# A change to a kernel

A Trainium2 kernel in Tile for eight cores. Each change is traced through the code before it is run; then its result is given, and at the end why.

## The inputs

From the reference program:

~~~python
D_MODEL = 2048
BATCH = 1
SEQ = 256
DEPTH = 1
RMS_EPS = 1e-6
ATTN_HEADS = 16
ATTN_HEAD_DIM = 128
Q_LORA = 512
KV_LORA = 256
IDX_HEADS = 16
IDX_DIM = 64
INDEX_TOPK = 256
Q_BLOCK = 128
SSM_EXPAND = 2
SSM_INNER = SSM_EXPAND * D_MODEL
SSM_HEAD_DIM = 64
SSM_HEADS = SSM_INNER // SSM_HEAD_DIM
SSM_GROUPS = 8
SSM_HEADS_PER_GROUP = SSM_HEADS // SSM_GROUPS
SSM_STATE = 128
SSM_CONV = 4
SSM_CONV_DIM = SSM_INNER + 2 * SSM_GROUPS * SSM_STATE
SSM_CHUNK = 256
PEER_HEADS = 8
PEER_NKEYS = 128
PEER_EXPERTS = PEER_NKEYS * PEER_NKEYS
PEER_KEY_DIM = 128
PEER_TOPK = 16
PEER_BLOCK = 128
IN_WIDTHS = (Q_LORA, KV_LORA, IDX_DIM, IDX_HEADS, SSM_INNER, SSM_CONV_DIM, SSM_HEADS, D_MODEL, D_MODEL)
IN_WIDTH = sum(IN_WIDTHS)
IN_OFFSETS = tuple(int(o) for o in np.cumsum(IN_WIDTHS)[:-1])
kernel_name = "hybrid_dsa_mamba2_peer_block"
~~~

The reference program's inputs, by name, type and shape, before any split over the cores:

~~~text
x: bfloat16 [1, 256, 2048]
g_norm1: bfloat16 [1, 2048]
w_in: bfloat16 [1, 2048, 15248]
g_cq: bfloat16 [1, 512]
g_ckv: bfloat16 [1, 256]
w_uq: bfloat16 [1, 512, 2048]
w_ukv: bfloat16 [1, 256, 4096]
g_qn: bfloat16 [1, 128]
g_kn: bfloat16 [1, 128]
w_iq: bfloat16 [1, 512, 1024]
w_o_attn: bfloat16 [1, 2048, 2048]
conv_w: bfloat16 [1, 4, 6144]
conv_b: bfloat16 [1, 6144]
dt_bias: bfloat16 [1, 64]
a_log: bfloat16 [1, 64]
d_skip: bfloat16 [1, 64]
g_ssm: bfloat16 [1, 4096]
w_o_ssm: bfloat16 [1, 4096, 2048]
w_out: bfloat16 [1, 2048, 2048]
g_norm2: bfloat16 [1, 2048]
w_peer_q: bfloat16 [1, 2048, 2048]
peer_keys: bfloat16 [1, 8, 2, 128, 128]
peer_u: bfloat16 [1, 16384, 2048]
peer_v: bfloat16 [1, 16384, 2048]
~~~

## The kernel

This version passes the check below. Parts that the changes do not touch are left out, as marked.

~~~python
import ml_dtypes
import numpy as np
from concourse import bass, mybir
BF = mybir.dt.bfloat16
F32 = mybir.dt.float32
U32 = mybir.dt.uint32
ALU = mybir.AluOpType
ACT = mybir.ActivationFunctionType
AX = mybir.AxisListType
G8 = [list(range(8))]
EIGHT = ("core_a", "core_b", "hbm")
EPS = 1e-6
NEG = -1.0e30
SENT = -3.0e38
KB = 1024
# ... lines 16 to 29 left out
        for tt in range(2):
# ... lines 31 to 51 left out
def kernel(tc, ins, outs):
    nc = tc.nc
    V, S, P, T, SY = nc.vector, nc.scalar, nc.gpsimd, nc.tensor, nc.sync
# ... lines 55 to 59 left out
    with tc.manual_schedule(engines={mybir.EngineType.PE, mybir.EngineType.DVE, mybir.EngineType.Activation, mybir.EngineType.Pool}), tc.sbuf_pool(name="small", bufs=1) as sm, tc.sbuf_pool(name="arena", bufs=1) as ar, \
            tc.psum_pool(name="pa", bufs=3) as ppa, tc.psum_pool(name="pf", bufs=5) as ppf:
        def at(shape, dtype, off, name, bufs=1):
            return ar.tile(shape, dtype, name=name, offset=off, bufs=bufs)
        def pa(shape, dtype=F32):
            return ppa.tile(shape, dtype, name="pa", tag="pa")
        def pf(shape, dtype=F32):
            return ppf.tile(shape, dtype, name="pf", tag="pf")
# ... lines 68 to 74 left out
        class Region:
            def __init__(self, lo, hi):
                self.cur, self.hi = lo, hi
            def __call__(self, shape, dtype, name, bufs=1):
# ... lines 79 to 81 left out
                assert self.cur <= self.hi, (name, self.cur, self.hi)
# ... lines 83 to 86 left out
        def ld(out, in_, depth=3, behind=None):
            i = SY.dma_start(out=out, in_=in_).ins
            if behind is not None:
# ... lines 90 to 94 left out
            chain.append(i)
            return i
        RA = Region(0, 64 * KB)
        RM = Region(152 * KB, 184 * KB)
# ... lines 99 to 105 left out
        call = [RA([128, 848], F32, f"call{tt}") for tt in range(2)]
        constb = sm.tile([128, constb_np.shape[1]], BF, name="constb")
        S.dma_start(out=constb[:, 0:256], in_=constb_d[:, 0:256])
# ... lines 109 to 115 left out
        for tt in range(2):
# ... lines 117 to 119 left out
        S.dma_start(out=vecs[0:16, :], in_=ins["g_norm1"][0, :].rearrange("(k p) -> k p", p=128))
# ... lines 121 to 126 left out
        S.activation(warm[:], onesb[:], ACT.Exp)
        mhalf = sm.tile([128, 8], F32, name="mhalf")
        V.memset(mhalf[:], -0.5)
# ... lines 130 to 142 left out
        P.dma_start(out=vecs[36:40, :], in_=cw[0, :, bass.ds(pid * 128 + 4096, 128)])
        P.dma_start(out=vecs[40:41, :], in_=cb[0:1, bass.ds(pid * 128 + 4096, 128)])
        P.dma_start(out=vecs[41:45, :], in_=cw[0, :, bass.ds(pid * 128 + 5120, 128)])
        P.dma_start(out=vecs[45:46, :], in_=cb[0:1, bass.ds(pid * 128 + 5120, 128)])
# ... lines 147 to 149 left out
        P.dma_start(out=vecs[32:36, :], in_=cb[0, bass.ds(pid * 512, 512)].rearrange("(c p) -> c p", p=128))
        g2b = sm.tile([128, 2], BF, name="g2b")
        P.dma_start(out=vecs[46:50, :], in_=ins["g_cq"][0, :].rearrange("(c p) -> c p", p=128))
        P.dma_start(out=vecs[50:52, :], in_=ins["g_ckv"][0, :].rearrange("(c p) -> c p", p=128))
        e1_block = tc.collective(replica_groups=G8, shared_outs=[call[tt][:].rearrange("p (r c) -> p r c", r=8) for tt in range(2)], sems=1)
# ... lines 155 to 160 left out
        cdiag0 = RM.cur
        cdiag = RM([128, 6, 4, 128], BF, "cdiag")
        dch = RM([128, 256], BF, "dch")
        V.memset(dch[:], 0.0)
        cins = [RM([128, 259], BF, f"cin{i}") for i in range(6)]
        for i in range(6):
            V.memset(cins[i][:, 0:3], 0.0)
        bct = RM([128, 2, 256], BF, "bct")
        xsT = RM([128, 4, 256], BF, "xsT")
# ... lines 170 to 187 left out
        hT = at([128, 16, 256], BF, 144 * KB, "hT")
# ... lines 189 to 192 left out
        xb = [[pf([128, 8, 128], BF) for _ in range(2)] for _ in range(2)]
        for tt in range(2):
            for k in range(16):
                T.transpose(xb[tt][k // 8][:, k % 8, :], xt[tt][:, k * 128:(k + 1) * 128], identb)
            if tt == 0:
# ... lines 198 to 202 left out
                V.tensor_copy(g1b[:], gps[:].unsqueeze(2).to_broadcast([128, 16, 2]))
                V.tensor_copy(g1T[:], gps[:])
                S.activation(junk[:], xt[0][:], ACT.Square, accum_out=ssq[:, 0:1])
        def gmul(k):
            pair = lambda t: t[:, k].rearrange("p k (c u) -> p k c u", u=2)
            V.tensor_tensor(pair(wgh), pair(wc), g1b[:, k].unsqueeze(2).to_broadcast([128, 8, 53, 2]), ALU.mult)
            for h in range(2):
                kh = slice(k.start + 4 * h, k.start + 4 * h + 4)
                P.tensor_tensor(wgf[:, kh], wc[:, kh], g1T[:, kh].unsqueeze(2).to_broadcast([128, 4, 106]), ALU.mult)
        def hts(lo, hi):
            for k in range(lo, hi):
                V.tensor_scalar(hT[:, k, :], xT[:, k, :], g1T[:, k:k + 1], None, ALU.mult)
# ... lines 215 to 220 left out
        S.activation(junk2[:], xt[1][:], ACT.Square, accum_out=ssq[:, 1:2])
        V.tensor_tensor(wgl[:, 8:12], wgf[:, 8:12], wgh[:, 8:12], ALU.subtract)
        ms = sm.tile([128, 2], F32, name="ms")
        V.tensor_scalar(ms[:], ssq[:], 1.0 / 2048, EPS, ALU.mult, ALU.add)
        V.tensor_tensor(wgl[:, 12:16], wgf[:, 12:16], wgh[:, 12:16], ALU.subtract)
        lat = [pa([128, 106]) for _ in range(2)]
        vps = pf([128, 52], BF)
# ... lines 228 to 231 left out
        rst = sm.tile([128, 2], F32, name="rst")
        P.tensor_tensor(rst[:], ms[:], mhalf[:, 0:2], ALU.pow)
# ... lines 234 to 236 left out
        def cdiags(*ii, eng=None):
            for i in ii:
                for j in range(4):
                    if eng is None:
                        S.activation(cdiag[:, i, j, :], identb, ACT.Copy, scale=vT[:, ccol(i, j):ccol(i, j) + 1])
# ... lines 242 to 244 left out
        def htsa(lo, hi):
            for k in range(lo, hi):
                S.activation(hT[:, k, :], xT[:, k, :], ACT.Copy, scale=g1T[:, k:k + 1])
        htsa(11, 13)
        def bcast_diag(col2, eng=None):
            diag = sm.tile([128, 2, 128], F32, name="diag")
            for tt in range(2):
                if eng is None:
                    V.tensor_scalar(diag[:, tt, :], ident, col2[:, tt:tt + 1], None, ALU.mult)
                else:
                    eng.activation(diag[:, tt, :], ident, ACT.Copy, scale=col2[:, tt:tt + 1])
# ... lines 256 to 261 left out
        for tt in range(2):
            gate_e1 = V.tensor_scalar(cm[tt][:], lat[tt][:], rst[:, tt:tt + 1], None, ALU.mult)
        call8 = [call[tt][:].rearrange("p (r c) -> p r c", r=8) for tt in range(2)]
        e1.wait_inc(e1.sems[0], sum(e1.remote_dma_broadcast_einops(call8[tt], cm[tt][:], remote_sem=e1.sems[0], repeat="R p f -> S p R f") for tt in range(2)), acquire=call8)
        e1_block.__exit__(None, None, None)
        dg = bcast_diag(rst, S)
# ... lines 268 to 286 left out
        for nm, n in (("g_qn", 128), ("g_kn", 128), ("g_ssm", 512), ("d_skip", 8)):
            rv[nm] = rowv[:, o:o + n]
            rows.append((rv[nm], ins[nm][0:1, :].to_broadcast([128, n])))
            o += n
        xown = RM([128, 2, 256], BF, "xown")
        rows.append((xown[:], x_d[0, :, bass.ds(pid * 256, 256)].rearrange("(t p) c -> p t c", p=128)))
        wz = [at([128, 8, 512], BF, (88 + 8 * i) * KB, f"wz{i}") for i in range(2)]
        big = [(wuq[:], ins["w_uq"][0].rearrange("(k p) c -> p k c", p=128)), (wukv[:], ins["w_ukv"][0].rearrange("(k p) c -> p k c", p=128))]
        for i in range(4):
            big.append((wz[i // 2][:, 4 * (i % 2):4 * (i % 2) + 4, :], w_in[0, 512 * i:512 * i + 512, bass.ds(pid * 512 + 848, 512)].rearrange("(k p) c -> p k c", p=128)))
# ... lines 297 to 309 left out
            for g in range(4):
                ld(un[j][32 * g:32 * g + 32], ins["peer_u"][0, j * 128:(j + 1) * 128, 512 * g:512 * g + 512].rearrange("(m k) d -> k m d", k=32),
                   depth=8, behind=behind)
        def utrans(*jj):
            for j in jj:
                uT[j] = at([128, 8, 128, 2], BF, int((nat[j - 1] if j else 28) * KB), f"uT{j}")
                src = un[j][:].rearrange("p m d -> p (m d)").bitcast(U32).rearrange("p (m h b i) -> p m b h i", m=4, h=2, b=8)
                dst = uT[j][:].rearrange("p b e z -> p (b e z)").bitcast(U32).rearrange("p (b m k) -> p m b k", b=8, m=4)
                for m in range(4):
                    V.transpose(dst[:, m], src[:, m])
        uload(0)
        uload(1)
        woa = at([128, 16, 256], BF, 80 * KB, "woa")
        for q in range(2):
            ld(woa[:, 8 * q:8 * q + 8, :], ins["w_o_attn"][0, 1024 * q:1024 * q + 1024, :].rearrange("(k p) c -> p k c", p=128), depth=8 if q == 0 else 5)
        def proj(i, lo=0, hi=16, b=None):
            if b is None:
                b = pf([128, 256])
            for k in range(lo, hi):
                lw = wbc[i - 4][:, k, :] if i >= 4 else wxs[i // 2][:, k, (i % 2) * 128:(i % 2 + 1) * 128]
                T.matmul(b[:], lhsT=lw, rhs=hT[:, k, :], start=(k == 0), stop=(k == 15))
            return b
        def cin(i, b):
            V.tensor_tensor(cins[i][:, 3:259], b[:], rstb[:], ALU.mult)
        def conv(i):
            c = pf([128, 256])
            for j in range(4):
                T.matmul(c[:], lhsT=cdiag[:, i, j, :], rhs=cins[i][:, j:j + 256], start=(j == 0), stop=(j == 3))
            return c
        def silu(i, c):
            cc = ccol(i, 4)
            S.activation(bct[:, i - 4, :] if i >= 4 else xsT[:, i, :], c[:], ACT.Silu, bias=vT[:, cc:cc + 1])
        def table(func):
            S.activation(warm[:], onesb[:], func)
        def cqscale(cc, hi=True, lo=True):
            d, g, b = (cqT, gqc, cqp[cc // 2][:, cc % 2, :]) if cc < 4 else (ckT, gkc, ckp[:, cc - 4, :])
            c = cc % 4
            if hi:
                S.activation(d[0][:, c, :], b, ACT.Copy, scale=g[:, c:c + 1])
            if lo:
                V.scalar_tensor_tensor(d[1][:, c, :], b, g[:, c:c + 1], d[0][:, c, :], ALU.mult, ALU.subtract)
        def ctrans(c0):
            b = (pf if c0 < 512 else pa)([128, 2, 256])
            for c in range(2):
                for tt in range(2):
                    T.transpose(b[:, c, tt * 128:(tt + 1) * 128], call[tt][:, c0 + c * 128:c0 + (c + 1) * 128], ident)
            return b
        p0 = proj(0)
        rbp = bcast_mm(dg)
        rstb = sm.tile([128, 256], F32, name="rstb")
        V.tensor_copy(rstb[:], rbp[:])
        cin(0, p0)
        dtp = pf([128, 2, 8])
        dtk = sm.tile([128, 2, 8], F32, name="dtk")
        for tt in range(2):
            for k in range(16):
                T.matmul(dtp[:, tt, :], lhsT=hT[:, k, tt * 128:(tt + 1) * 128], rhs=wdt[:, k, :], start=(k == 0), stop=(k == 15))
        for tt in range(2):
            V.tensor_scalar(dtk[:, tt, :], dtp[:, tt, :], rst[:, tt:tt + 1], None, ALU.mult)
        p1 = proj(1, 0, 8)
        cdiags(0, eng=V)
        def convp(i):
            t = [at([128, 256], F32, (130 + j) * KB, f"cp{i}_{j}") for j in range(4)]
            for j in range(4):
                S.activation(t[j][:], cins[i][:, j:j + 256], ACT.Copy, scale=vT[:, ccol(i, j):ccol(i, j) + 1])
            P.tensor_tensor(t[0][:], t[0][:], t[1][:], ALU.add)
            P.tensor_tensor(t[2][:], t[2][:], t[3][:], ALU.add)
            P.tensor_tensor(t[0][:], t[0][:], t[2][:], ALU.add)
            return t[0]
        ssc = sm.tile([128, 2, 2], F32, name="ssc")
        cj = RA([128, 512], BF, "cj")
        rsc = sm.tile([128, 2], F32, name="rsc")
        epsr = sm.tile([128, 2, 4], F32, name="epsr")
        WG = Region(WG0, WG0 + 18 * KB)
        cqT = [WG([128, 4, 256], BF, f"cqT{i}") for i in range(2)]
        ckT = [WG([128, 2, 256], BF, f"ckT{i}") for i in range(2)]
        kxT = [WG([128, 256], BF, f"kxT{i}") for i in range(2)]
        kx2 = [WG([128, 2, 64], F32, f"kx2_{tt}") for tt in range(2)]
        csf = WG([128, 4, 32], F32, "csf")
        csT = [RA([128, 4, 32], BF, f"csT{i}") for i in range(2)]
# ... lines 390 to 395 stand in the diff
                            cqp[q][:].rearrange("p c (t n) -> p c t n", t=2)[:, :, :, bass.ds(pid * 16, 16)],
                            gqc[:, 2 * q:2 * q + 2].unsqueeze(2).unsqueeze(3).to_broadcast([128, 2, 2, 16]), ALU.mult)
        V.tensor_copy(csT[0][:], csf[:])
        V.tensor_tensor(csT[1][:], csf[:], csT[0][:], ALU.subtract)
        kxp = pa([128, 256])
        for tt in range(2):
            T.transpose(kxp[:, tt * 128:(tt + 1) * 128], kx2[tt][:].rearrange("p a c -> p (a c)"), ident)
        dtt = pf([8, 256])
        for tt in range(2):
            T.transpose(dtt[:, tt * 128:(tt + 1) * 128], dtk[:, tt, :], ident)
        wb = pa([128, 16])
        for tt in range(2):
            T.matmul(wb[:], lhsT=selx[:, tt, :], rhs=call[tt][:, 832:848], start=(tt == 0), stop=(tt == 1))
        proj(1, 8, 16, p1)
        hvf = sm.tile([8, 4], F32, name="hvf")
        V.tensor_copy(dcm[:, 1, :], dtt[:])
        S.copy(kxT[0][:], kxp[:])
        V.tensor_tensor(kxT[1][:], kxp[:], kxT[0][:], ALU.subtract)
        for cc in range(4):
            cqscale(cc)
        P.tensor_copy(hvf[:, 0:2], hv[:])
        wm = sm.tile([128, 2, 2, 4], F32, name="wm")
        w4 = sm.tile([128, 4], F32, name="w4")
# ... lines 419 to 424 stand in the diff
            for i in range(2):
                for k in range(4):
                    T.matmul(qb[:, h, :], lhsT=wiq[:, k, h * 128:(h + 1) * 128], rhs=csT[i][:, k, :], start=(n == 0), stop=(n == 7))
                    n += 1
        qiT = [RA([128, 8, 32], BF, f"qiT{i}") for i in range(2)]
        S.copy(qiT[0][:], qb[:])
        V.tensor_tensor(qiT[1][:], qb[:], qiT[0][:], ALU.subtract)
        p2 = proj(2, 0, 8)
        S.activation(hvf[:, 2:3], hvf[:, 1:2], ACT.Exp)
        S.activation(dcm[:, 2, :], dcm[:, 1, :], ACT.Abs, bias=hvf[:, 0:1])
        S.activation(dcm[:, 2, :], dcm[:, 2, :], ACT.Exp, scale=-1.0)
        P.tensor_scalar(dcm[:, 3, :], dcm[:, 1, :], hvf[:, 0:1], 0.0, ALU.add, ALU.max)
        nat[6], nat[7] = wuqo, RA.cur / KB
        rls = [RA([128, 256], F32, f"rl{i}") for i in range(2)] + [at([128, 256], F32, (128 + i) * KB, f"rl{2 + i}") for i in range(2)]
        def ilogits(i):
            z, g = i // 2, i % 2
            b = pa([128, 256])
            for n, (a, kk) in enumerate(((0, 0), (1, 0), (0, 1))):
                T.matmul(b[:], lhsT=qiT[a][64 * z:64 * z + 64, 4 * g:4 * g + 4, :].rearrange("p h q -> p (h q)"), rhs=kxT[kk][64 * z:64 * z + 64, :], start=(n == 0), stop=(n == 2))
            V.tensor_scalar(rls[i][:], b[:], 0.0, w4[:, i:i + 1], ALU.max, ALU.mult)
        ilogits(0)
        ilogits(1)
        cdiags(1, eng=V)
        cin(1, p1)
        proj(2, 8, 16, p2)
        ilogits(2)
        ilogits(3)
        c0 = conv(0)
        c1 = conv(1)
        V.tensor_tensor(rls[0][:], rls[0][:], rls[1][:], ALU.add)
        V.tensor_tensor(rls[2][:], rls[2][:], rls[3][:], ALU.add)
        V.tensor_tensor(rls[0][:], rls[0][:], rls[2][:], ALU.add)
        S.activation(dcm[:, 2, :], dcm[:, 2, :], ACT.Ln, bias=1.0)
        table(ACT.Silu)
        silu(0, c0)
        silu(1, c1)
        cin(2, p2)
        p3 = proj(3, 0, 8)
        scp = pa([32, 256])
        T.matmul(scp[:], lhsT=fold, rhs=rls[0][:], start=True, stop=True)
        work = RA([32, 256], F32, "work")
        m8 = sm.tile([32, 8], F32, name="m8")
        V.scalar_tensor_tensor(work[:], nonc, NEG, scp[:], ALU.mult, ALU.add)
        proj(3, 8, 16, p3)
        P.tensor_tensor(dcm[:, 0, :], dcm[:, 2, :], dcm[:, 3, :], ALU.add)
        P.tensor_scalar(dcm[:, 2, :], dcm[:, 0, :], hvf[:, 2:3], -1.0, ALU.mult, ALU.mult)
        def topk():
            for _ in range(8):
                V.max(m8[:], work[:])
                yield
                V.match_replace(work[:], m8[:], work[:], SENT)
                yield
        tk = topk()
        def step(n=1):
            for _ in range(n):
                next(tk, None)
        a2 = convp(2)
        silu(2, a2)
        step(3)
        V.tensor_tensor_scan(dcm[:, 1, :], dcm[:, 4, :], dcm[:, 2, :], 0.0, ALU.mult, ALU.add)
        V.tensor_copy(dch[0:8, :], dcm[:, 1, :])
        P.tensor_tensor(dcm[:, 2, :], dcm[:, 1, :], dch[0:8, :], ALU.subtract)
        dcl = RA([8, 256], BF, "dcl")
        P.tensor_copy(dcl[:], dcm[:, 2, :])
        P.tensor_tensor(dch[64:72, :], dcm[:, 2, :], dcl[:], ALU.subtract)
        S.copy(dch[32:40, :], dcl[:])
        step(1)
        cin(3, p3)
        step(2)
        ckp = ctrans(512)
        p4 = proj(4)
        cin(4, p4)
        step(1)
        cqscale(4)
        step(1)
        cqscale(5)
        step(1)
        dps = pf([128, 2, 2, 8])
        for tt in range(2):
            for w in range(2):
                T.transpose(dps[:, tt, w, :], dcm[:, w, tt * 128:(tt + 1) * 128], ident[0:8, 0:8])
# ... lines 506 to 520 stand in the diff
        m01 = RA([32, 256], BF, "m01")
# ... lines 522 to 547 stand in the diff
        cbs = RM([128, 3, 128], BF, "cbs")
        S.copy(cbs[:], cbp[:])
        ex = sm.tile([128, 2, 8], F32, name="ex")
        V.tensor_tensor(ex[:, 0, :], c0b[:], dct[:, 0, 1, :], ALU.subtract)
        V.tensor_tensor(ex[:, 1, :], dct[:, 1, 1, :], c0b[:], ALU.subtract)
        S.activation(ex[:], ex[:], ACT.Exp)
        gq = sm.tile([128, 128], F32, name="gq")
        V.tensor_scalar(gq[:], rv["g_qn"], 128.0 ** -0.5, None, ALU.mult)
        V.tensor_tensor(ex[:, 0, :], ex[:, 0, :], dct[:, 0, 0, :], ALU.mult)
        ss8 = sm.tile([128, 2, 4], F32, name="ss8")
        qkn0 = RA.cur
        qkn = [RA([128, 4, 128], F32, f"qkn{tt}") for tt in range(2)]
        vv = RA([128, 2, 2, 128], BF, "vv")
        rs8 = sm.tile([128, 2, 4], F32, name="rs8")
        def qkv(tt):
            qp = pa([128, 2, 128])
            n = 0
            for i in range(2):
                for k in range(4):
                    T.matmul(qp[:].rearrange("p j d -> p (j d)"), lhsT=cqT[i][:, k, tt * 128:(tt + 1) * 128], rhs=wuq[:, k, :], start=(n == 0), stop=(n == 7))
                    n += 1
            kp = pf([128, 2, 2, 128])
            n = 0
            for i in range(2):
                for k in range(2):
                    kv = slice(0, 2 - i)
                    T.matmul(kp[:, :, kv, :], lhsT=ckT[i][:, k, tt * 128:(tt + 1) * 128], rhs=wukv[:, k, :].rearrange("p (j a d) -> p j a d", j=2, a=2)[:, :, kv, :], start=(n == 0), stop=(n == 3))
                    n += 1
            return qp, kp
        def qkss(tt, qp, kp):
            for j in range(2):
                S.activation(cj[:, 0:128], qp[:, j, :], ACT.Square, accum_out=ss8[:, tt, j:j + 1], scale=128.0 ** -0.5)
            for j in range(2):
                S.activation(cj[:, 0:128], kp[:, j, 0, :], ACT.Square, accum_out=ss8[:, tt, 2 + j:3 + j], scale=128.0 ** -0.5)
            S.activation(vv[:, tt], kp[:, :, 1, :], ACT.Copy, scale=rsc[:, tt:tt + 1])
            V.tensor_tensor(rs8[:, tt, :], ss8[:, tt, :], epsr[:, tt, :], ALU.add)
            P.tensor_tensor(rs8[:, tt, :], rs8[:, tt, :], mhalf[:, 0:4], ALU.pow)
        def qknorm(tt, qp, kp):
            for j in range(2):
                V.scalar_tensor_tensor(qkn[tt][:, j, :], qp[:, j, :], rs8[:, tt, j:j + 1], gq[:], ALU.mult, ALU.mult)
            for j in range(2):
                V.scalar_tensor_tensor(qkn[tt][:, 2 + j, :], kp[:, j, 0, :], rs8[:, tt, 2 + j:3 + j], rv["g_kn"], ALU.mult, ALU.mult)
        qk0 = qkv(0)
        wd = [RM([128, 8, 128], BF, f"wd{tt}") for tt in range(2)]
        V.tensor_tensor(wd[0][:], dec[:, 0], cbs[:, 0:1, :].to_broadcast([128, 8, 128]), ALU.mult)
        qk1 = qkv(1)
        V.tensor_tensor(wd[1][:], dec[:, 1], cbs[:, 1:2, :].to_broadcast([128, 8, 128]), ALU.mult)
        qkss(0, *qk0)
        qknorm(0, *qk0)
# ... lines 597 to 611 stand in the diff
                b = pf([128, 256])
            for k in range(lo, hi):
                T.matmul(b[:], lhsT=wg[i // 2][:, k, (i % 2) * 128:(i % 2 + 1) * 128], rhs=hT[:, k, :], start=(k == 0), stop=(k == 15))
            return b
        def gtanh(i, b):
            V.tensor_tensor(thg[:, i, :], b[:], rstb[:], ALU.mult)
            S.activation(thg[:, i, :], thg[:, i, :], ACT.Tanh, scale=0.5)
        qkT = [RA([128, 4, 256], BF, f"qkT{i}") for i in range(2)]
        assert RA.cur <= 60 * KB, RA.cur / KB
        def qkt(w):
            b = pa([128, 2, 256])
            for j in range(2):
                for tt in range(2):
                    T.transpose(b[:, j, tt * 128:(tt + 1) * 128], qkn[tt][:, 2 * w + j, :], ident)
            S.copy(qkT[0][:, 2 * w:2 * w + 2, :], b[:])
            V.tensor_tensor(qkT[1][:, 2 * w:2 * w + 2, :], b[:], qkT[0][:, 2 * w:2 * w + 2, :], ALU.subtract)
        ssy = sm.tile([128, 2], F32, name="ssy")
        RZ = Region(128 * KB, 136 * KB)
        y2 = [RZ([128, 512], F32, f"y2_{tt}") for tt in range(2)]
        yj = RZ([128, 512], F32, "yj")
        msy = sm.tile([128, 2], F32, name="msy")
        rsy = sm.tile([128, 2], F32, name="rsy")
        RY = Region(cdiag0, cdiag0 + 6 * KB)
        ysT = [RY([128, 4, 128], BF, f"ysT{tt}") for tt in range(2)]
        yns = [RY([128, 512], BF, f"yn{tt}") for tt in range(2)]
        def yout(tt):
            yp = pf([128, 512])
            for h in range(8):
                T.matmul(yp[:, h * 64:(h + 1) * 64], lhsT=wd[tt][:, h, :], rhs=xdt[tt][:, h, :], start=(h == 0), stop=False)
            T.matmul(yp[:], lhsT=identb, rhs=xd[tt][:].rearrange("p h e -> p (h e)"), start=False, stop=True)
            return yp
        def ysq(tt):
            S.activation(yj[:], y2[tt][:], ACT.Square, accum_out=ssy[:, tt:tt + 1])
        def ypow(tt):
            V.tensor_scalar(msy[:, tt:tt + 1], ssy[:, tt:tt + 1], 1.0 / 512, EPS, ALU.mult, ALU.add)
            P.tensor_tensor(rsy[:, tt:tt + 1], msy[:, tt:tt + 1], mhalf[:, 0:1], ALU.pow)
        def ynorm(tt):
            V.scalar_tensor_tensor(yns[tt][:], y2[tt][:], rsy[:, tt:tt + 1], rv["g_ssm"], ALU.mult, ALU.mult)
        def ytrans(tt):
            b = pf([128, 4, 128], BF)
            for c in range(4):
                T.transpose(b[:, c, :], yns[tt][:, c * 128:(c + 1) * 128], identb)
            return S.copy(ysT[tt][:], b[:])
        atT = sm.tile([128, 2, 256], BF, name="atT")
        lg = [at([128, 2, 256], F32, qkn0 + tt * 2 * KB, f"lg{tt}") for tt in range(2)]
        pb = [at([128, 2, 256], BF, WG0 + (10 + tt) * KB, f"pb{tt}") for tt in range(2)]
        mx = [sm.tile([128, 3, 2], F32, name=f"mx{tt}") for tt in range(2)]
        def attout(tt):
            pT = at([128, 2, 2, 128], BF, WG0 + (8 + tt) * KB, f"pT{tt}")
            tb = pa([128, 2, 2, 128], BF)
            for j in range(2):
                for st in range(tt + 1):
                    T.transpose(tb[:, j, st, :], pb[tt][:, j, st * 128:(st + 1) * 128], identb)
            S.copy(pT[:, :, 0:tt + 1, :], tb[:, :, 0:tt + 1, :])
            return pT
        def attout2(tt, pT):
            ob = pa([128, 2, 128])
            for j in range(2):
# ... lines 670 to 676 stand in the diff
        xdt = [at([128, 8, 64], BF, (140 + st) * KB, f"xdt{st}") for st in range(3)]
        xd = [RM([128, 8, 64], BF, f"xd{st}") for st in range(2)]
        for st in range(2):
            xp = pf([128, 512], BF)
            for c in range(4):
                T.transpose(xp[:, c * 128:(c + 1) * 128], xsT[:, c, st * 128:(st + 1) * 128], identb)
            S.copy(xtok[st][:].rearrange("p h e -> p (h e)"), xp[:])
        qknorm(1, *qk1)
        for st in range(2):
            V.tensor_tensor(xdt[st][:], xtok[st][:], dct[:, st, 0, :].unsqueeze(2).to_broadcast([128, 8, 64]), ALU.mult)
            P.tensor_tensor(xd[st][:], xtok[st][:], rv["d_skip"].unsqueeze(2).to_broadcast([128, 8, 64]), ALU.mult)
        V.tensor_tensor(xdt[2][:], xtok[0][:], ex[:, 0, :].unsqueeze(2).to_broadcast([128, 8, 64]), ALU.mult)
        keys = sm.tile([128, 2, 128], BF, name="keys")
        ld(keys[:], ins["peer_keys"][0, 0].rearrange("c k d -> k c d"))
        for j in range(2, 5):
            uload(j)
        aall = at([128, 8, 512], BF, WG0, "aall")
        sall = at([128, 8, 2, 4, 128], BF, 12 * KB, "sall")
        with tc.collective(replica_groups=G8, shared_outs=[aall[:], sall[:, :, 0], sall[:, :, 1]], sems=3, stream="m") as cc:
            def e3a():
                n = cc.remote_dma_broadcast_einops(aall[:], atT[:].rearrange("p j t -> p (j t)"), remote_sem=cc.sems[2], repeat="R p f -> S p R f")
                cc.wait_inc(cc.sems[2], n, acquire=[aall[:]])
            def e3(tt):
# ... lines 700 to 713 stand in the diff
                b = pa([128, 2, 256])
                for j in range(2):
                    for n, (a, kk) in enumerate(((0, 0), (1, 0), (0, 1))):
                        T.matmul(b[:, j, 0:sl], lhsT=qkT[a][:, j, tt * 128:(tt + 1) * 128], rhs=qkT[kk][:, 2 + j, 0:sl], start=(n == 0), stop=(n == 2))
                lgb.append(b)
            for tt in range(2):
                sl = 128 * (tt + 1)
                V.scalar_tensor_tensor(lg[tt][:, :, 0:sl], mall[:, tt:tt + 1, 0:sl].to_broadcast([128, 2, sl]), NEG, lgb[tt][:, :, 0:sl], ALU.mult, ALU.add)
                V.tensor_reduce(mx[tt][:, 0, :], lg[tt][:, :, 0:sl], AX.X, ALU.max, negate=True)
                for j in range(2):
                    S.activation(lg[tt][:, j, 0:sl], lg[tt][:, j, 0:sl], ACT.Exp, bias=mx[tt][:, 0, j:j + 1], accum_out=mx[tt][:, 1, j:j + 1])
            def probs(tt):
                sl = 128 * (tt + 1)
                V.reciprocal(mx[tt][:, 2, :], mx[tt][:, 1, :])
                for j in range(2):
                    V.tensor_scalar(pb[tt][:, j, 0:sl], lg[tt][:, j, 0:sl], mx[tt][:, 2, j:j + 1], None, ALU.mult)
            yp0 = yout(0)
            yp1 = yout(1)
# ... lines 732 to 738 stand in the diff
            yo = at([128, 8, 64], F32, dcmo, "yo")
            yof = yo[:].rearrange("p h e -> p (h e)")
            V.tensor_tensor(yo[:], op[:], ex[:, 1, :].unsqueeze(2).to_broadcast([128, 8, 64]), ALU.mult)
            pT0, pT1 = attout(0), attout(1)
# ... lines 743 to 749 stand in the diff
            gate(1, 8, 16, g1)
            e3a()
            ysq(1)
            ypow(1)
            gtanh(0, g0)
            ytrans(0)
            e3(0)
            ynorm(1)
            gtanh(1, g1)
            g2_ = gate(2)
            gate_e3 = ytrans(1)
            e3(1)
        gtanh(2, g2_)
        utrans(1)
        g3 = gate(3)
        gtanh(3, g3)
        utrans(2)
        xTown = sm.tile([128, 2, 2, 128], BF, name="xTown")
        xps = pf([128, 2, 2, 128], BF)
        for tt in range(2):
            xz = xown[:, tt, :].rearrange("p (c z) -> p z c", z=2)
            for z in range(2):
                T.transpose(xps[:, tt, z, :], xz[:, z, :], identb)
        S.copy(xTown[:], xps[:])
        wout = at([128, 16, 256], BF, 176 * KB, "wout")
        for q in range(2):
            ld(wout[:, 8 * q:8 * q + 8, :], ins["w_out"][0, 1024 * q:1024 * q + 1024, :].rearrange("(k p) c -> p k c", p=128), depth=8, behind=gate_e3 if q == 0 else None)
        wpq = at([128, 16, 256], BF, 168 * KB, "wpq")
        wpqv = ins["w_peer_q"][0].rearrange("(r b i z) c -> r i b (z c)", r=8, b=8, i=16)
        uload(5)
        def ldwpq(r, behind=None):
            ld(wpq[16 * r:16 * r + 16].rearrange("p (b z) c -> p b (z c)", z=2), wpqv[r], depth=8, behind=behind)
        for r in range(8):
            ldwpq(r)
        RX = Region(8 * KB, 12 * KB)
        RS = Region(84 * KB, 86 * KB)
        mxall = [at([128, 8, 2, 128], BF, (160 + 4 * tt) * KB, f"mxall{tt}") for tt in range(2)]
        xall = at([128, 2, 8, 2, 128], BF, 152 * KB, "xall")
        halves = [slice(128 * tt, 128 * tt + 128) for tt in range(2)]
        def oattn(tt):
            b = pf([128, 2, 128])
            for mc in range(2):
                for k in range(16):
                    T.matmul(b[:, mc, :], lhsT=woa[:, k, mc * 128:(mc + 1) * 128], rhs=aall[:, k // 2, (k % 2) * 256 + 128 * tt:(k % 2) * 256 + 128 * tt + 128], start=(k == 0), stop=(k == 15))
            tg = thg[:, 0:2, halves[tt]]
            V.scalar_tensor_tensor(tg, tg, 1.0, b[:], ALU.add, ALU.mult)
        def ossm(tt):
            last = []
            for mc in range(2):
                b = pf([128, 128])
                for k in range(32):
                    T.matmul(b[:], lhsT=wos[:, k, mc * 128:(mc + 1) * 128], rhs=sall[:, k // 4, tt, k % 4, :], start=(k == 0), stop=(k == 31))
                tg = thg[:, 2 + mc, halves[tt]]
                V.scalar_tensor_tensor(tg, tg, 1.0, b[:], ALU.add, ALU.mult)
                last.append(V.tensor_tensor(mix[tt][:, mc], thg[:, mc, halves[tt]], tg, ALU.add))
            return last[1]
        mix = [RX([128, 2, 128], BF, f"mix{tt}") for tt in range(2)]
        x1T = [sm.tile([128, 2, 128], F32, name=f"x1T{tt}") for tt in range(2)]
        x1g = [RX([128, 2, 128], BF, f"x1g{tt}") for tt in range(2)]
        sq = [RX([128, 2, 128], BF, f"sq{tt}") for tt in range(2)]
        s8 = [RS([8, 128], F32, f"s8_{tt}") for tt in range(2)]
        srow = [RS([1, 128], F32, f"srow{tt}") for tt in range(2)]
        g2 = sm.tile([128, 2], F32, name="g2")
        V.tensor_copy(g2[:], g2b[:])
        iob = sm.tile([128, 128, 2], BF, name="iob")
        V.tensor_copy(iob[:], iota.unsqueeze(2).to_broadcast([128, 128, 2]))
        def wo(tt):
            for z in range(2):
                b = pf([128, 128])
                for n in range(16):
                    k = 2 * (n % 8) + n // 8
                    T.matmul(b[:], lhsT=wout[:, k, :].rearrange("p (c z) -> p z c", z=2)[:, z, :], rhs=mxall[tt][:, k // 2, k % 2, :], start=(n == 0), stop=(n == 15))
                V.scalar_tensor_tensor(x1T[tt][:, z], b[:], 0.5, xTown[:, tt, z], ALU.mult, ALU.add)
                last = V.tensor_scalar(x1g[tt][:, z], x1T[tt][:, z], g2[:, z:z + 1], None, ALU.mult)
            S.activation(sq[tt][:], x1T[tt][:], ACT.Square)
            return last
        def wosum(tt):
            rb = pa([1, 128])
            for z in range(2):
                T.matmul(rb[:], lhsT=onesb[:], rhs=sq[tt][:, z, :], start=(z == 0), stop=(z == 1))
            S.copy(srow[tt][:], rb[:])
# ... lines 831 to 857 left out
        def rms2(tt):
            rp = pa([128, 1])
            T.matmul(rp[:], lhsT=s8[tt][:], rhs=ones[0:8, 0:1], start=True, stop=True)
            V.tensor_scalar(ms2[:, tt:tt + 1], rp[:], 1.0 / 2048, EPS, ALU.mult, ALU.add)
            P.tensor_tensor(rst2[:, tt:tt + 1], ms2[:, tt:tt + 1], mhalf[:, 0:1], ALU.pow)
        def scores(tt):
# ... lines 864 to 867 left out
            S.activation(scs[tt][:], b[:], ACT.Copy, scale=rst2[:, tt:tt + 1])
        with tc.collective(replica_groups=G8, shared_outs=[xall[:, tt, :, z] for tt in range(2) for z in range(2)] + [t[:] for t in s8], sems=6, stream="y") as cc:
# ... lines 870 to 880 left out
            kb = pf([128, 2, 128], BF)
# ... lines 882 to 901 left out
        def unit(j, tt=None):
            if ub[j // 2] is None:
                ub[j // 2] = pf([128, 2, 256])
            b = ub[j // 2]
            o, r = (slice(0, 256), slice(0, 2)) if tt is None else (halves[tt], tt)
# ... lines 907 to 911 left out
        def unitdone(jp):
            rb = rstb2[:].unsqueeze(1).to_broadcast([128, 2, 256])
            if jp < 6:
                S.copy(uts[jp % 2][:], ub[jp][:])
                P.tensor_tensor(uts[jp % 2][:], uts[jp % 2][:], rb, ALU.mult)
            else:
                V.tensor_tensor(uts[jp % 2][:], ub[jp][:], rb, ALU.mult)
# ... lines 919 to 926 left out
        def route(tt):
# ... lines 928 to 943 left out
            V.tensor_tensor(cand[:], s16[:, 0, :].unsqueeze(2).to_broadcast([128, 16, 16]),
                            s16[:, 1:2, :].to_broadcast([128, 16, 16]), ALU.add)
# ... lines 946 to 964 left out
            S.activation(tp[:], tp[:], ACT.Exp, bias=ng[:, 0:1], accum_out=ng[:, 1:2])
# ... lines 966 to 973 left out
            for c in cc2:
                V.tensor_tensor(eqs[c][:], hlf[:, c, :].unsqueeze(2).to_broadcast([128, 16, 16]),
                                iota[:, 0:16].unsqueeze(1).to_broadcast([128, 16, 16]), ALU.is_equal)
            yield
            for c in cc2:
                P.tensor_tensor(eqs[c][:], eqs[c][:], i16f[:, c:c + 1, :].to_broadcast([128, 16, 16]), ALU.mult)
            yield
            for c in cc2:
                V.tensor_reduce(res[tt][:, 1 + c, :], eqs[c][:], AX.X, ALU.add)
# ... lines 983 to 1002 left out
        def onehots(tt):
            tv = [rts[tt][:, c, :].rearrange("p (t u) -> p t u", u=2).unsqueeze(2).to_broadcast([128, 8, 128, 2]) for c in range(3)]
            io = iob[:].unsqueeze(1).to_broadcast([128, 8, 128, 2])
# ... lines 1006 to 1010 left out
        def gates(tt, lo=0, hi=4):
            if lo == 0:
# ... lines 1013 to 1015 left out
            for q in range(lo, hi):
# ... lines 1017 to 1020 left out
            if hi == 4:
                a2a_in("r", [(gr[tt][:].rearrange("j r i p -> j r (i p)"), g[:].rearrange("j s i p -> j (s i p)"), "R j (S f) -> S j R f")])
        def finish_gates(tt, lo=0, hi=4):
            if lo == 0:
                gs[tt] = at([128, 16, 128], BF, (160 + 4 * tt) * KB, f"gs{tt}")
            for i in range(lo, hi):
# ... lines 1027 to 1115 left out
        def vchunk(i, q, mids=(), w=512):
            tt, d0, n = parts[i]
            w = min(n, w)
            b = pf([128, w])
# ... lines 1120 to 1125 left out
        def reduce(i, q):
# ... lines 1127 to 1130 left out
            V.tensor_tensor(fin[i][:, q * w:q * w + w], fb[:], x1o[1][:].rearrange("p r f -> p (r f)")[:, d0 + q * w:d0 + q * w + w], ALU.add)
        def red(i, q):
            return lambda: reduce(i, q)
        def vsum(i):
            V.tensor_reduce(fsum[i][:], yrv[i][:].rearrange("q r f -> q f r"), AX.X, ALU.add)
            V.tensor_tensor(fin[i][:], fsum[i][:], x1q[i][:], ALU.add)
# ... lines 1137 to 1169 left out
        for i, (tt, d0, n) in list(enumerate(parts))[2:]:
            SY.dma_start(out=out[0, tt * 128:(tt + 1) * 128, d0:d0 + n], in_=fall[i][:])
~~~

## The check

Each version is built for the chip and then run in the instruction-level simulator with its race detector on. The run must end, and the outputs must be finite and agree with the reference within bounds. A version can fail by a data race, a semaphore race, a deadlock, NaN or inf, wrong values, a read of memory that it has not written, or a refusal by the build. The simulator fills memory that was never written with NaN and refuses most reads of bytes that still belong to an earlier tile. Tile gives a tile its slot at its first write; tiles of one tag take their slots in the order in which the code first writes them, while other ready work may be reordered; a deadlock over slots is found when the kernel is built.

## Change 1, to the kernel above

~~~diff
--- before.py
+++ after.py
@@ -390,6 +390,10 @@
         gqc, gkc = vT[:, 46:50], vT[:, 50:52]
         for tt in range(2):
             S.copy(kx2[tt][:], call[tt][:, 768:832].unsqueeze(1).to_broadcast([128, 2, 64]))
+        for tt in range(2):
+            S.activation(cj[:], call[tt][:, 0:512], ACT.Square, accum_out=ssc[:, 0, tt:tt + 1], scale=512.0 ** -0.5)
+        for tt in range(2):
+            S.activation(cj[:, 0:256], call[tt][:, 512:768], ACT.Square, accum_out=ssc[:, 1, tt:tt + 1], scale=256.0 ** -0.5)
         cqp = [ctrans(0), ctrans(256)]
         for q in range(2):
             V.tensor_tensor(csf[:, 2 * q:2 * q + 2, :].rearrange("p c (t i) -> p c t i", t=2),
@@ -419,6 +423,12 @@
         for z in range(2):
             V.tensor_tensor(wm[:, z], wb[:].rearrange("p (g a z) -> p z g a", g=2, a=4)[:, z], hm.unsqueeze(1).to_broadcast([128, 2, 4]), ALU.mult)
         V.tensor_reduce(w4[:], wm[:].rearrange("p z g a -> p (z g) a"), AX.X, ALU.add)
+        V.tensor_scalar(rsc[:], ssc[:, 1], EPS, None, ALU.add)
+        P.tensor_tensor(rsc[:], rsc[:], mhalf[:, 0:2], ALU.pow)
+        for w in range(2):
+            V.tensor_scalar(epsr[:, :, 2 * w:2 * w + 2], ssc[:, w].unsqueeze(2).to_broadcast([128, 2, 2]), EPS, EPS * EPS, ALU.mult, ALU.add)
+        rsth = sm.tile([128, 2], F32, name="rsth")
+        V.tensor_scalar(rsth[:], rst[:], 0.5, None, ALU.mult)
         qb = pa([128, 8, 32])
         for h in range(8):
             n = 0
@@ -506,15 +516,11 @@
         dct = sm.tile([128, 2, 2, 8], F32, name="dct")
         V.tensor_copy(dct[:], dps[:])
         a3 = convp(3)
-        silu(3, a3)
         step(1)
-        for tt in range(2):
-            S.activation(cj[:], call[tt][:, 0:512], ACT.Square, accum_out=ssc[:, 0, tt:tt + 1], scale=512.0 ** -0.5)
         p5 = proj(5)
         c4 = conv(4)
         silu(4, c4)
-        for tt in range(2):
-            S.activation(cj[:, 0:256], call[tt][:, 512:768], ACT.Square, accum_out=ssc[:, 1, tt:tt + 1], scale=256.0 ** -0.5)
+        silu(3, a3)
         step(1)
         cin(5, p5)
         step(16)
@@ -522,26 +528,48 @@
         V.scalar_tensor_tensor(m01[:], work[:], -2.0e38, nonc, ALU.is_ge, ALU.max)
         mall = sm.tile([128, 2, 256], BF, name="mall")
         allgather([(mall[:, tt, :], m01[16 * tt:16 * tt + 16, :]) for tt in range(2)], "R p f -> S (R p) f")
-        V.tensor_scalar(rsc[:], ssc[:, 1], EPS, None, ALU.add)
-        P.tensor_tensor(rsc[:], rsc[:], mhalf[:, 0:2], ALU.pow)
-        for w in range(2):
-            V.tensor_scalar(epsr[:, :, 2 * w:2 * w + 2], ssc[:, w].unsqueeze(2).to_broadcast([128, 2, 2]), EPS, EPS * EPS, ALU.mult, ALU.add)
+        z2 = [RM([128, 512], F32, f"z2_{tt}") for tt in range(2)]
+        zth = at([128, 512], F32, 138 * KB, "zth")
+        def zproj(tt, lo=0, hi=16, zp=None):
+            if zp is None:
+                zp = pf([128, 512])
+            for k in range(lo, hi):
+                T.matmul(zp[:], lhsT=hT[:, k, tt * 128:(tt + 1) * 128], rhs=wz[k // 8][:, k % 8, :], start=(k == 0), stop=(k == 15))
+            return zp
+        def zgate(tt, zp):
+            S.activation(zth[:], zp[:], ACT.Tanh, scale=rsth[:, tt:tt + 1])
+        def zgate2(tt, zp):
+            V.scalar_tensor_tensor(z2[tt][:], zth[:], 1.0, zp[:], ALU.add, ALU.mult)
         c0b = sm.tile([128, 8], F32, name="c0b")
         dif = at([128, 2, 8, 128], F32, 128 * KB, "dif")
         dec = at([128, 2, 8, 128], BF, 136 * KB, "dec")
-        for hp in range(4):
+        rb = []
+        def rowsum(hp):
             b = pf([128, 2, 256])
             for i in range(2):
                 T.matmul(b[:, i, :], lhsT=selrow[0:72, 2 * hp + i, :], rhs=dch[0:72, :], start=True, stop=False)
                 T.matmul(b[:, i, :], lhsT=identb, rhs=tri2, start=False, stop=True)
-            if hp == 0:
+            if hp == 1:
                 c5 = conv(5)
                 silu(5, c5)
                 table(ACT.Exp)
+            rb.append(b)
+        def decay(hp):
+            b = rb[hp]
             V.tensor_copy(c0b[:, 2 * hp:2 * hp + 2], b[:, :, 127])
             V.tensor_tensor(dif[:, :, 2 * hp:2 * hp + 2, :].rearrange("p t h u -> p h t u"), b[:].rearrange("p h (t u) -> p h t u", t=2),
                             dct[:, :, 1, 2 * hp:2 * hp + 2].rearrange("p t h -> p h t").unsqueeze(3).to_broadcast([128, 2, 2, 128]), ALU.subtract)
             S.activation(dec[:, :, 2 * hp:2 * hp + 2, :], dif[:, :, 2 * hp:2 * hp + 2, :], ACT.Exp)
+        rowsum(0)
+        rowsum(1)
+        zp0 = zproj(0)
+        decay(0)
+        decay(1)
+        zgate(0, zp0)
+        for hp in range(2, 4):
+            rowsum(hp)
+            decay(hp)
+        zgate2(0, zp0)
         cbp = pf([128, 3, 128])
         for i, (s, t) in enumerate(((0, 0), (1, 1), (0, 1))):
             T.matmul(cbp[:, i, :], lhsT=bct[:, 0, s * 128:(s + 1) * 128], rhs=bct[:, 1, t * 128:(t + 1) * 128], start=True, stop=True)
@@ -597,15 +625,6 @@
         wos = at([128, 32, 256], BF, 64 * KB, "wos")
         for q in range(4):
             ld(wos[:, 8 * q:8 * q + 8, :], ins["w_o_ssm"][0, 1024 * q:1024 * q + 1024, :].rearrange("(k p) c -> p k c", p=128))
-        z2 = [RM([128, 512], F32, f"z2_{tt}") for tt in range(2)]
-        def zproj(tt, lo=0, hi=16, zp=None):
-            if zp is None:
-                zp = pf([128, 512])
-            for k in range(lo, hi):
-                T.matmul(zp[:], lhsT=hT[:, k, tt * 128:(tt + 1) * 128], rhs=wz[k // 8][:, k % 8, :], start=(k == 0), stop=(k == 15))
-            return zp
-        def zgate(tt, zp):
-            S.activation(z2[tt][:], zp[:], ACT.Silu, scale=rst[:, tt:tt + 1])
         thg = at([128, 4, 256], F32, 60 * KB, "thg")
         def gate(i, lo=0, hi=16, b=None):
             if b is None:
@@ -670,7 +689,6 @@
                 for st in range(tt + 1):
                     T.matmul(ob[:, j, :], lhsT=vv[:, st, j, :], rhs=pT[:, j, st, :], start=(st == 0), stop=(st == tt))
             return S.copy(atT[:, :, tt * 128:(tt + 1) * 128], ob[:])
-        zp0 = zproj(0)
         qkss(1, *qk1)
         utrans(0)
         xtok = [RM([128, 8, 64], BF, f"xtok{st}") for st in range(2)]
@@ -700,14 +718,12 @@
                 n = cc.remote_dma_broadcast_einops(sall[:, :, tt].rearrange("p r c t -> p r (c t)"), ysT[tt][:].rearrange("p c t -> p (c t)"),
                                                    remote_sem=cc.sems[tt], repeat="R p f -> S p R f")
                 cc.wait_inc(cc.sems[tt], n, acquire=[sall[:, :, tt]])
-            table(ACT.Silu)
-            zgate(0, zp0)
             zp1 = zproj(1, 0, 8)
             qkt(0)
             qkt(1)
             zproj(1, 8, 16, zp1)
             zgate(1, zp1)
-            table(ACT.Exp)
+            zgate2(1, zp1)
             lgb = []
             for tt in range(2):
                 sl = 128 * (tt + 1)
@@ -732,7 +748,7 @@
             op = pf([128, 8, 64])
             T.matmul(op[:].rearrange("p h e -> p (h e)"), lhsT=cbs[:, 2, :], rhs=xdt[2][:].rearrange("p h e -> p (h e)"), start=True, stop=True)
             probs(0)
-            V.tensor_tensor(y2[0][:], z2[0][:], yp0[:], ALU.mult)
+            V.scalar_tensor_tensor(y2[0][:], z2[0][:], rsth[:, 0:1], yp0[:], ALU.mult, ALU.mult)
             ysq(0)
             probs(1)
             g0 = gate(0)
@@ -743,7 +759,7 @@
             ypow(0)
             V.tensor_tensor(yof, yof, yp1[:], ALU.add)
             ynorm(0)
-            V.tensor_tensor(y2[1][:], z2[1][:], yof, ALU.mult)
+            V.scalar_tensor_tensor(y2[1][:], z2[1][:], rsth[:, 1:2], yof, ALU.mult, ALU.mult)
             g1 = gate(1, 0, 8)
             attout2(0, pT0)
             gate_a = attout2(1, pT1)
~~~

### Trace

1. The diff, hunk by hunk.
 - a: four ACT Squares move up, ahead of `cqp`. They use scratch `cj` and write `ssc`.
 - b: the `rsc` and `epsr` computations move up, and new `rsth` [128,2] F32 is added in `sm`.
 - c: `silu(3, a3)` moves behind `silu(4, c4)`, and the old Squares leave.
 - d: `z2`, `zproj` and `zgate` move up. New `zth` [128,512] F32 sits in the arena at 138 KB. `zgate` becomes a Tanh into `zth`, and `zgate2` is new. The decay loop splits into `rowsum` and `decay`, with `conv(5)` in `rowsum(1)` and `zproj(0)`, `zgate`, `zgate2` between.
 - e: the old definitions of `z2`, `zproj` and `zgate` leave.
 - f: the late `zp0 = zproj(0)` leaves.
 - g: the Silu/Exp table loads and `zgate(0, zp0)` leave, and `zgate2(1, zp1)` is added.
 - h, i: both `y2` products become `scalar_tensor_tensor` with `rsth`.

2. Hunk a. Is everything it reads written? `call` is filled by the broadcasts that the collective wait `acquire=call8` counts, and the preceding line `S.copy(kx2[tt][:], call[tt][:, 768:832]...)` already reads it. `ssc` and `cj` are created before this place. The four Squares share `cj` on ACT as write-only scratch. The accumulators land in the separate columns `ssc[:, 0, tt]` and `ssc[:, 1, tt]`.

3. Hunk b. `rsc` reads `ssc[:, 1]` and `epsr` reads `ssc[:, w]`, all four columns written in hunk a. `mhalf` was set by `V.memset(mhalf[:], -0.5)`. `rsth` reads `rst`, written by the Pool `pow` earlier. Later readers are `cqscale`, which does not touch `rsc`, and `qkss`, which comes much later. Tile supplies the cross-engine waits for these named tiles.

4. Hunk c. `a3` is `t[0]`, the tile at 130 KB. `dif` at 128 KB, 2*8*128*4 = 8192 bytes, covers 128 to 136 KB and is first written in `decay(0)`. `silu(3, a3)` now stands behind `silu(4, c4)` but still ahead of every `decay`, so the cp3 tiles can be released before `dif` takes their bytes.

5. PSUM slots of tag `pf`, five in all. `p5` goes after `cin(5)`, `c4` after `silu(4)`. Then b0, b1, `c5` and `zp0` are taken: four live at most. `decay(0)` and `decay(1)` free b0 and b1, `silu(5, c5)` frees c5, and rowsum(2), rowsum(3) take b2 and b3, with `zp0` still live. `zgate2(0, zp0)` frees `zp0` before `kp` of `qkv` arrives. No cycle over `pf` here.

6. The new arithmetic. silu(x) = 0.5x(1 + tanh(x/2)) with x = rst*zp. The Tanh has scale `rsth` = 0.5*rst, `z2` = (th + 1)*zp, and the `y2` line multiplies by `rsth`. The value is right. `zgate2` has one PSUM tensor input (`zp`) and one SBUF tensor input (`zth`). The `y2` line for tt = 0 has `z2` in SBUF and `yp0` in PSUM; for tt = 1 both are in SBUF. The Trainium skill's PSUM page allows at most one PSUM tensor input to VectorE, and this holds.

7. RM space. `z2` adds 2*2048 bytes ahead of `cbs`, `wd`, `xtok` and `xd`, and the same 4096 bytes leave later. The total is unchanged, only the order differs.

8. The place of `zth`. `zth = at([128, 512], F32, 138 * KB, "zth")`: 512*4 = 2048 bytes, 138 to 140 KB. Its neighbour two lines on: `dec = at([128, 2, 8, 128], BF, 136 * KB, "dec")`: 2*8*128*2 = 4096 bytes, 136 to 140 KB. So `zth` lies exactly on `dec[:, 1]`. Are their lives disjoint?
 `dec` is first written by `S.activation(dec[:, :, 2 * hp:...` in `decay(0)`, and again in `decay(1)`. Then comes `zgate(0, zp0)`, the first write of `zth`, on ACT. After it, `decay(2)` and `decay(3)` write further heads of `dec`, also on ACT. The last reads are `wd[0]` from `dec[:, 0]` and `wd[1]` from `dec[:, 1]`, later on DVE. The lives overlap.

9. What happens to that overlap? A tile takes its bytes at its first write, so `dec` takes 136 to 140 KB at `decay(0)`. `zth` at its first write must have the release of `dec`, and that release depends on all of `dec`'s accessors, among them the ACT writes of `decay(2)` and `decay(3)`. `manual_schedule` names Activation, DVE, PE and Pool, so the ACT order is as written: the Tanh stands in front of those Exps. The Tanh waits for `dec` to be released, and `dec` waits for Exps queued behind the Tanh.

10. Could another order avoid it? If `zth` were to take its bytes first, `dec` would have to wait for `zth`, whose last access is `zgate2(1, zp1)` inside the later collective, after `wd`. That is no way out, and the written order forbids it anyway. If the overlap were let through without a wait, the Tanh would overwrite `dec[:, 1]` heads 0 to 3 before `wd[1]` reads them, a stale read or wrong values. The slot rule comes first.

11. Remaining places. The second use, `zgate(1, zp1)` then `zgate2(1, zp1)`, follows the `wd` reads, so alone it would fit behind `dec`. `xdt` starts at 140 KB and `y2`, `yj` stay inside 128 to 136 KB, so neither meets `zth`. Loads for `wz` are issued on lines partly left out; nothing printed shows them late enough to matter.

12. Ranking. Steps 2 to 7 close. The certain fault is `zth` on the upper half of a live `dec`: a cyclic wait on ACT, found when the kernel is built. A read of foreign bytes is the second possibility, should the builder not wait for overlapping offsets. The forecast is a deadlock.

Verdict before the run: it deadlocks (chance of passing: 4 in 100).

### Result

The version deadlocked.

~~~text
concourse.bass_interp.DeadlockException: Deadlock detected!
Tile zth_833 (needed by I-877, InstActivation from kernel.py::540) is waiting for a slot of tag 'offset=141312 bytes=2048 bufs=1 align_bytes=32' of pool 'arena' (bufs=1); live tiles on the bytes of that tag's free slots: dec_836.
Tile pf_1006 (needed by I-1007, InstMatmult from kernel.py::700) is waiting for a slot of tag 'pf' (without tag= or offset=, a tile's tag is its name) of pool 'pf' (bufs=5); all of that tag's slots are held by pf_1000, pf_854, pf_895, pf_922, pf_939.
Tile un2_1023 (needed by I-1024, InstDMACopy from kernel.py::88) is waiting for a slot of tag 'offset=90112 bytes=4096 bufs=1 align_bytes=32' of pool 'arena' (bufs=1); live tiles on the bytes of that tag's free slots: wz0_376.
If the tiles on a line above must be live at the same time, raise bufs= for their tag or give some of them another tag.
If tiles on the same bytes must be live at the same time, give one of them other bytes, for example with offset= or a larger ring window.
Core 0, ins I-885, InstActivation from kernel.py::562 deadlocked waiting for instruction I-877, InstActivation from kernel.py::540 to start in instruction I-885
Core 0, ins I-893, InstActivation from kernel.py::562 deadlocked waiting for instruction I-885, InstActivation from kernel.py::562 to start in instruction I-893
Core 0, ins I-894, InstTensorScalarPtr from kernel.py::542 deadlocked waiting for instruction I-877, InstActivation from kernel.py::540 to complete in instruction I-894
Core 0, ins I-900, InstTensorCopy from kernel.py::577 deadlocked waiting for instruction I-893, InstActivation from kernel.py::562 to start in instruction I-900
Core 0, ins I-902, InstTensorTensor from kernel.py::579 deadlocked waiting for instruction I-894, InstTensorScalarPtr from kernel.py::542 to start in instruction I-902
[cut]
~~~

## Trying a fix

Steps 8 and 9 found it: offset 141312 is 138 * 1024, `zth_833` waits on `dec_836`, and I-885, the next `decay` Exp, waits behind Tanh I-877. The repair needs bytes outside `dec`; `z2[tt]`, equal in shape and dtype, can hold the Tanh until `zgate2` rewrites it.

~~~diff
--- before.py
+++ after.py
@@ -530,5 +530,4 @@
         allgather([(mall[:, tt, :], m01[16 * tt:16 * tt + 16, :]) for tt in range(2)], "R p f -> S (R p) f")
         z2 = [RM([128, 512], F32, f"z2_{tt}") for tt in range(2)]
-        zth = at([128, 512], F32, 138 * KB, "zth")
         def zproj(tt, lo=0, hi=16, zp=None):
             if zp is None:
@@ -538,7 +537,7 @@
             return zp
         def zgate(tt, zp):
-            S.activation(zth[:], zp[:], ACT.Tanh, scale=rsth[:, tt:tt + 1])
+            S.activation(z2[tt][:], zp[:], ACT.Tanh, scale=rsth[:, tt:tt + 1])
         def zgate2(tt, zp):
-            V.scalar_tensor_tensor(z2[tt][:], zth[:], 1.0, zp[:], ALU.add, ALU.mult)
+            V.scalar_tensor_tensor(z2[tt][:], z2[tt][:], 1.0, zp[:], ALU.add, ALU.mult)
         c0b = sm.tile([128, 8], F32, name="c0b")
         dif = at([128, 2, 8, 128], F32, 128 * KB, "dif")
~~~

With `zth` gone, no wait on `dec` stands before the Tanh. The in-place product keeps the same element order, as `oattn` already does with `tg`, and takes no new bytes. `z2[0]` is now first written by ACT before `decay(2)`, so an earlier tile still live on its `RM` bytes could stop it; left-out lines keep that open. At most four `pf` tiles must be live together, so a second deadlock there seems unlikely. Chance of passing: 85 in 100.

The patched version passed the check.

The pass confirms that the Tanh no longer waits for `dec`, and that the earlier first write of `z2[0]` meets no lasting holder on its `RM` bytes, a doubt which the forecast left on left-out lines. The patched version was not run on a chip. The patch cures the fault for the check: the early `zproj(0)` and the Tanh form stay, and nothing of the change but the separate scratch is given up.

## Why change 1 failed

The rule is the statement on slots under "The check": a tile takes its bytes at its first write, so it waits there for the release of a tile still live on them. That wait cannot end when an access which the release needs stands later on the same manually ordered engine. Before the change `zgate` wrote its Silu straight into `z2[tt]`, and there was no `zth`.

On a chip. The build stops while the instructions are being ordered, so no program exists and nothing reaches a chip.

The trace in hindsight. Steps 8 and 9 decided it: the byte overlap, then the Exps queued behind the Tanh.

Step 1 is false in placing `zgate2` between the `rowsum` and `decay` calls: `zgate2(0, zp0)` stands behind `decay(3)`.

Step 3 is false in "Later readers are `cqscale`". `cqscale` reads none of `rsc`, `epsr` or `rsth`; `qkss` reads the first two, and `zgate` and the `y2` lines read `rsth`.

Step 8 is false in "two lines on": the `dec` line stands 13 lines below the `zth` line. Its byte arithmetic recounts correctly.

The result settles the doubt in step 10, whether the overlap would pass without a wait: it did not. Step 11 left the `wz` loads open on left-out lines; the pass of the patched version, which keeps `zproj(0)` at its early place, shows no fault there.

To carry over. When a change adds a scratch tile at a fixed arena offset, compute its byte range against every neighbour placed by offset. If the ranges overlap, check whether an access of the earlier tile is still queued behind the scratch tile's first write on the same manually ordered engine, or waits for that write through other instructions.
